# A change to a kernel

A Trainium2 kernel in Tile. Each change is traced through the code before it is run; then its result is given, and at the end why.

## The inputs

From the reference program:

~~~python
D_MODEL = 1024
BATCH = 1
SEQ = 1024
DEPTH = 1
MEM_LEN = 256
EPS = 1e-6
GLA_HEADS = 4
GLA_DK = 64
GLA_DV = 128
GLA_RANK = 16
GLA_TAU = 16.0
GLA_CHUNK = 64
SWA_HEADS = 8
SWA_KV_HEADS = 2
SWA_DH = 64
WINDOW = 128
REL_BUCKETS = 32
REL_MAX_DIST = 128
CROSS_HEADS = 4
CROSS_DH = D_MODEL // CROSS_HEADS
D_FF = 2816
CONV_WIDTH = 3
GLA_KW = GLA_HEADS * GLA_DK
GLA_VW = GLA_HEADS * GLA_DV
SWA_QW = SWA_HEADS * SWA_DH
SWA_KVW = SWA_KV_HEADS * SWA_DH
D_MIX = GLA_VW + SWA_QW
IN_SPLITS = (GLA_KW, GLA_KW, GLA_VW, GLA_VW, GLA_RANK, SWA_QW, SWA_KVW, SWA_KVW)
D_IN = 2320
kernel_name = "hybrid_gla_swa_parallel_heads"
_drawn_inputs = setup_inputs
def setup_inputs(seed: int = 0) -> dict:
    key = jax.random.key(seed)
    ks = jax.random.split(key, 24)
    f32 = jnp.float32
    def nrm(k, shape, scale):
        return jax.random.normal(k, shape, f32) * scale
    def gain(k, shape):
        return 1.0 + 0.02 * jax.random.normal(k, shape, f32)
    return {
        "x": nrm(ks[0], (BATCH, SEQ, D_MODEL), 1.0),
        "mem": nrm(ks[1], (BATCH, MEM_LEN, D_MODEL), 1.0),
        "norm_mix": gain(ks[2], (DEPTH, D_MODEL)),
        "w_in": nrm(ks[3], (DEPTH, D_MODEL, D_IN), D_MODEL ** -0.5),
        "w_alpha": nrm(ks[4], (DEPTH, GLA_RANK, GLA_KW), GLA_RANK ** -0.5),
        "b_alpha": nrm(ks[5], (DEPTH, GLA_KW), 0.1),
        "gla_gain": gain(ks[6], (DEPTH, GLA_DV)),
        "rel_bias": nrm(ks[7], (REL_BUCKETS, SWA_HEADS), 0.5),
        "sinks": nrm(ks[8], (DEPTH, SWA_HEADS), 0.5),
        "w_out": nrm(ks[9], (DEPTH, D_MIX, D_MODEL), D_MIX ** -0.5),
        "norm_cross": gain(ks[10], (DEPTH, D_MODEL)),
        "norm_mem": gain(ks[11], (DEPTH, D_MODEL)),
        "w_q_c": nrm(ks[12], (DEPTH, D_MODEL, D_MODEL), D_MODEL ** -0.5),
        "w_k_c": nrm(ks[13], (DEPTH, D_MODEL, D_MODEL), D_MODEL ** -0.5),
        "w_v_c": nrm(ks[14], (DEPTH, D_MODEL, D_MODEL), D_MODEL ** -0.5),
        "w_o_c": nrm(ks[15], (DEPTH, D_MODEL, D_MODEL), D_MODEL ** -0.5),
        "norm_ffn": gain(ks[16], (DEPTH, D_MODEL)),
        "w_up": nrm(ks[17], (DEPTH, D_MODEL, 2 * D_FF), D_MODEL ** -0.5),
        "conv_w": nrm(ks[18], (DEPTH, CONV_WIDTH, 2 * D_FF), CONV_WIDTH ** -0.5),
        "conv_b": nrm(ks[19], (DEPTH, 2 * D_FF), 0.01),
        "w_down": nrm(ks[20], (DEPTH, D_FF, D_MODEL), D_FF ** -0.5),
        "norm_final": gain(ks[21], (D_MODEL,)),
    }
def setup_inputs(seed=0):
    import zlib
    import numpy as np
    out = dict(_drawn_inputs(seed))
    spreads = {}
    factors = {'norm_mix': 3.032,
     'b_alpha': 2.792,
     'gla_gain': 6.208,
     'sinks': 28.939,
     'norm_cross': 8.0,
     'norm_mem': 8.0,
     'norm_ffn': 12.017,
     'conv_b': 24.029,
     'norm_final': 7.523}
    for name, (base, spread) in spreads.items():
        noise = np.random.default_rng([zlib.crc32(name.encode()), seed]).standard_normal(out[name].shape)
        drawn = base * np.exp(spread * noise) if base else spread * noise
        out[name] = __import__('jax').numpy.asarray(drawn.astype(out[name].dtype))
    for name, factor in factors.items():
        out[name] = (out[name] * factor).astype(out[name].dtype)
    return out
~~~

## The kernel

This version passes the check below. Parts that the changes do not touch are left out, as marked.

~~~python
import itertools
import math
from contextlib import ExitStack, contextmanager
import numpy as np
import concourse.bass as bass
import concourse.tile as tile
from concourse import mybir
from concourse.masks import make_identity
F32 = mybir.dt.float32
F32R = mybir.dt.float32r
BF16 = mybir.dt.bfloat16
I32 = mybir.dt.int32
AF = mybir.ActivationFunctionType
ALU = mybir.AluOpType
PSUM = bass.MemoryType.PSUM
DRAM = bass.MemoryType.DRAM
P = 128
T = 1024
D = 1024
NT = T // P
NK = D // P
MEM = 256
# ... lines 23 to 26 left out
NREL = 383
NW = 6
NPLAIN = 2
AHEAD = 2
# ... lines 31 to 44 left out
class Layer:
# ... lines 46 to 62 left out
    def stage(self, shape=(P, NK, P)):
        return self.wnew("st", shape, F32, 3)
# ... lines 65 to 73 left out
    def bank(self, role):
        return self.psum.tile([P, 512], F32, name=self.name("ps" + role), tag=role, bufs=self.roles[role])
    def split(self, src, hi, lo, gain=None):
        nc = self.nc
        if gain is None:
            h = nc.scalar.copy(out=hi, in_=src)
            l = nc.vector.tensor_tensor(out=lo, in0=src, in1=hi.bitcast(F32), op=ALU.subtract)
        else:
            h = nc.scalar.mul(out=hi, in_=src, mul=gain)
            l = nc.vector.scalar_tensor_tensor(out=lo, in0=src, scalar=gain, in1=hi.bitcast(F32),
                                               op0=ALU.mult, op1=ALU.subtract)
        return h, l
    def load(self, pieces, shape=(P, NK, P), alloc=None, parts=1, gains=None):
        st = self.fetch(pieces, shape)
        if gains is not None:
            self.nc.vector.tensor_tensor(out=st, in0=st, in1=gains.unsqueeze(2).to_broadcast(list(shape)),
                                         op=ALU.mult)
# ... lines 91 to 93 left out
        for c in range(0, shape[1], n):
            self.split(st[:, c:c + n], hi[:, c:c + n], lo[:, c:c + n])
        return hi, lo
    def fetch(self, pieces, shape=(P, NK, P)):
        st = self.stage(shape)
        for dst, src in pieces:
            self.fetched = self.nc.sync.dma_start(out=dst(st), in_=src)
        return st
    @staticmethod
    def columns(w, c0):
        return [(lambda t: t, w.rearrange("(kt p) c -> p kt c", p=P)[:, :, c0:c0 + P])]
    def load_cols(self, w, c0, gains=None):
        return self.load(self.columns(w, c0), gains=gains)
    def mm3(self, out, lh, ll, rh, rl, start, stop):
        mm = self.nc.tensor.matmul
        mm(out, lhsT=lh, rhs=rh, start=start, stop=False)
        mm(out, lhsT=lh, rhs=rl, start=False, stop=False)
        mm(out, lhsT=ll, rhs=rh, start=False, stop=stop)
    def proj_t(self, w, act, evac, order=range(NK), role="F"):
        hi, lo = w
        order = list(order)
        for h in range(2):
# ... lines 116 to 119 left out
            evac(slice(512 * h, 512 * h + 512), ps)
# ... lines 121 to 127 left out
    def rsqrt_steps(self, dst, ssq, n, width):
# ... lines 129 to 132 left out
        def guess():
            nc.vector.tensor_scalar(out=v, in0=ssq, scalar1=1.0 / n, scalar2=EPS, op0=ALU.mult, op1=ALU.add)
            nc.scalar.activation(out=t, in_=v, func=AF.Ln)
            nc.scalar.activation(out=y, in_=t, func=AF.Exp, scale=-0.5)
        def newton():
            nc.vector.tensor_tensor(out=t, in0=y, in1=y, op=ALU.mult)
            nc.vector.tensor_tensor(out=t, in0=t, in1=v, op=ALU.mult)
            nc.vector.tensor_scalar(out=t, in0=t, scalar1=-0.5, scalar2=1.5, op0=ALU.mult, op1=ALU.add)
            nc.vector.tensor_tensor(out=dst, in0=y, in1=t, op=ALU.mult)
        return guess, newton
    def sumsq(self, src, acc, n):
        junk = self.const.tile([P, T], BF16, name=self.name("junk"), tag="junk", bufs=1)
        self.nc.scalar.activation(out=junk[:, :n], in_=src, func=AF.Square, accum_out=acc)
    def broadcast_rows(self, cols, bc, halves=(0, 1), role="O"):
        nc = self.nc
        for h in halves:
            ps = self.bank(role)
            for i in range(4):
                nc.tensor.matmul(ps[:, i * P:(i + 1) * P], rhs=self.ident, start=True, stop=True,
                                 lhsT=cols[:, 4 * h + i:4 * h + i + 1].to_broadcast([P, P]))
            nc.scalar.copy(out=bc[:, 512 * h:512 * h + 512], in_=ps)
    def rstd_half(self, r, sq, half):
        ps = self.bank("O")
        for i in range(4 * half, 4 * half + 4):
            self.nc.tensor.matmul(ps[:, i:i + 1], lhsT=sq[:, i * P:(i + 1) * P], rhs=self.ones[:, 0:1],
                                  start=True, stop=True)
        sl = slice(4 * half, 4 * half + 4)
# ... lines 160 to 169 left out
    def act_set(self, s, after):
        with self.tc.issue_after(after.ins):
            self.nc.scalar.preload_act_table_set(s)
    def constants(self):
# ... lines 174 to 179 left out
        rows = [("norm_mix", a["norm_mix"], 8), ("norm_mem", a["norm_mem"], 8), ("norm_cross", a["norm_cross"], 8),
                ("norm_ffn", a["norm_ffn"], 8), ("gla_gain", a["gla_gain"], 1), ("conv_b", a["conv_b"], 44),
# ... lines 182 to 185 left out
        self.vec_at = 0
    def vectors(self, group, new, queue):
        nc, base = self.nc, self.vec_at
        v = new("vrows", [P, P], bufs=2)
        at = 0
        for nm, src, n in group:
            queue.dma_start(out=v[at:at + n, :], in_=src.rearrange("o (n p) -> (o n) p", p=P))
            self.col[nm] = base + at
            at += n
        ps = self.bank("O")
        nc.tensor.transpose(ps[:, :at], v[:at, :], self.ident[:at, :at])
        nc.vector.tensor_copy(out=self.vec[:, base:base + at], in_=ps[:, :at])
# ... lines 198 to 209 stand in the diff
        return self.vec[:, c:c + n]
    def v(self, nm, i=0):
        c = self.col[nm] + i
        return self.vec[:, c:c + 1]
    def swa_bias(self, new):
        nc, a = self.nc, self.a
        oh = new("prob", [BUCKETS + 1, NREL], bufs=4)
        nc.sync.dma_start(out=oh, in_=a["onehot"])
        rel = self.small("rel", [BUCKETS + 1, 8], bufs=1)
        nc.vector.memset(rel[BUCKETS:BUCKETS + 1], NEG)
        nc.sync.dma_start(out=rel[:BUCKETS], in_=a["rel_bias"])
        ps = self.bank("O")
# ... lines 222 to 227 left out
        for g in range(2):
            hs = slice(4 * g, 4 * g + 4)
            nc.sync.dma_start(out=skew[hs].rearrange("h (q i) -> h q i", i=NREL),
                              in_=line[hs].unsqueeze(1).to_broadcast([4, P, NREL]))
        src = skew[:, 127:127 + P * (NREL - 1)].rearrange("h (q i) -> q h i", i=NREL - 1)
        self.bias = [new("bias", [P, 4, 256], bufs=2) for _ in range(2)]
        for g in range(2):
            nc.sync.dma_start(out=self.bias[g], in_=src[:, 4 * g:4 * g + 4, 0:256])
# ... lines 236 to 245 left out
        nc.vector.tensor_scalar(out=self.nsink, in0=self.sink, scalar1=-1.0, scalar2=None, op0=ALU.mult)
# ... lines 247 to 263 left out
        parts = [[new("wg", [P, 3, MEM], F32R, 8) for _ in range(2)] for _ in range(3)]
# ... lines 265 to 275 left out
    def memory_parts(self, new):
# ... lines 277 to 281 left out
        weights, banks, keys = {}, [], []
        def room():
            return new("la", [P, 2, 512], F32R, 2)
        def save(t, src, ds, part):
            def high():
                nc.scalar.copy(out=t[:, 0], in_=src)
            def low():
                nc.vector.tensor_tensor(out=t[:, 1], in0=src, in1=t[:, 0].bitcast(F32), op=ALU.subtract)
                for q, d in enumerate(ds):
                    dst = d.rearrange("p (s x m) -> p s x m", s=2, x=2)[:, :, part]
                    nc.gpsimd.dma_start(out=dst, in_=t[:, :, q * MEM:(q + 1) * MEM].bitcast(F32))
            return high, low
        def prepare(n):
            if n < 8:
                c, k = 2 * (n // 4), 2 * (n % 4)
                shape, pieces = (P, 2, 512), [(lambda t: t, wv[:, k:k + 2, 256 * c:256 * c + 512])]
            else:
                shape, pieces = (P, NK, P), self.columns(a["w_k_c"][0], (n - 8) * P)
            st = self.fetch(pieces, shape)
            def high():
                weights[n] = self.wslot("wh", shape), self.wslot("wl", shape)
                nc.scalar.copy(out=weights[n][0], in_=st)
            def low():
                nc.vector.tensor_tensor(out=weights[n][1], in0=st, in1=weights[n][0].bitcast(F32), op=ALU.subtract)
            return high, low
        def multiply(n):
            wh, wl = weights.pop(n)
            if n < 8:
                c, k = 2 * (n // 4), 2 * (n % 4)
                if k == 0:
                    banks[:] = [self.bank("O") for _ in range(2)]
                for i in range(2):
                    tk = slice(i * P, (i + 1) * P)
                    for q in range(2):
                        self.mm3(banks[i], mh[k + q][:, tk], ml[k + q][:, tk], wh[:, q], wl[:, q], k + q == 0,
                                 k + q == NK - 1)
                if k < NK - 2:
                    return []
                (h0, l0), (h1, l1) = (save(room(), banks[i], (v_d[c], v_d[c + 1]), i) for i in range(2))
# ... lines 321 to 334 left out
    def load_row(self, i, keep, new):
        t = keep("gr", (P, T), bufs=4) if i < 4 else new("prob", (P, T), bufs=4)
        self.nc.sync.dma_start(out=t, in_=self.a["x"][0, i * P:(i + 1) * P, :])
        return t
    def save_x(self, new):
        self.xt_d = self.dram.tile([NK, P, T], F32, name="xt_d")
        for k, (hi, lo) in enumerate(self.x):
            for h in range(2):
                sl = slice(512 * h, 512 * h + 512)
# ... lines 344 to 346 left out
    def row_weights(self, cols, ks=range(NK), alloc=None):
# ... lines 348 to 351 left out
        for g in range(ks.start, ks.stop, step):
            m = min(step, ks.stop - g)
            pieces, at = [], 0
            for c0, c in cols:
                pieces.append((lambda t, at=at, c=c: t[:, :, at:at + c], w[:, g:g + m, c0:c0 + c]))
                at += c
# ... lines 358 to 361 left out
    def row_tile(self, i, weights, evac, role="F"):
        n, hs, ls = weights
        ps = self.bank(role)
        tk = slice(i * P, (i + 1) * P)
        for k, (xh, xl) in enumerate(self.x):
            self.mm3(ps[:, :n], xh[:, tk], xl[:, tk], hs[k], ls[k], k == 0, k == NK - 1)
        evac(i, ps)
    def rows_a(self, keep, new):
        nc = self.nc
        self.ga = keep("ga", [P, NT, 16])
        self.sv = new("sv", [P, NT, P])
        self.gva = keep("gva", [P, NT, P])
        def evac(i, ps):
            r = self.rstd[:, i:i + 1]
            nc.scalar.mul(out=self.ga[:, i], in_=ps[:, 0:16], mul=r)
            for d, c in ((self.sv, 16), (self.gva, 144)):
                nc.vector.tensor_scalar(out=d[:, i], in0=ps[:, c:c + P], scalar1=r, scalar2=None, op0=ALU.mult)
# ... lines 379 to 381 left out
        def load_weights(k0, k1):
            st, at = self.stage((P, k1 - k0, n)), 0
            for c0, c in cols:
                nc.sync.dma_start(out=st[:, :, at:at + c], in_=w[:, k0:k1, c0:c0 + c])
                at += c
            return st
        hs, ls = [None] * NK, [None] * NK
        def split_weights(st, k0, k1):
            hi, lo = (self.wslot("w", (P, k1 - k0, n)) for _ in range(2))
            for k in range(k0, k1):
                hs[k], ls[k] = hi[:, k - k0], lo[:, k - k0]
                self.split(st[:, k - k0], hs[k], ls[k], self.v("norm_mix", k))
        xr = [self.load_row(0, keep, new)]
        st = [load_weights(0, 3), load_weights(3, 6)]
        xr.append(self.load_row(1, keep, new))
        st.append(load_weights(6, 8))
        xr += [self.load_row(i, keep, new) for i in range(2, NT)]
# ... lines 399 to 404 left out
        def transposed(i, k):
            tk = slice(i * P, (i + 1) * P)
            ps = self.bank("S").rearrange("p (k t) -> p k t", k=4)
            for q in range(4):
                nc.tensor.transpose(ps[:, q], xr[i][:, (k + q) * P:(k + q + 1) * P], self.ident)
            self.split(ps, xh[:, k:k + 4, tk], xl[:, k:k + 4, tk])
# ... lines 411 to 414 left out
        def products(ps, i, ks):
            tk = slice(i * P, (i + 1) * P)
            for k in ks:
                self.mm3(ps[:, :n], xh[:, k, tk], xl[:, k, tk], hs[k], ls[k], k == 0, k == NK - 1)
        e = mybir.EngineType
        with self.tc.manual_schedule(engines={e.PE, e.DVE, e.Activation}):
            transposed(0, 0)
            split_weights(st[0], 0, 3)
            transposed(0, 4)
            for i in range(NT):
                ps = self.bank("FO"[i % 2])
                cuts = (0, 3, 6, NK) if i == 0 else (0, NK)
                for k0, k1 in zip(cuts, cuts[1:]):
                    if i == 0 and k0:
                        split_weights(st[k0 // 3], k0, k1)
# ... lines 430 to 440 left out
    def rows_b(self, new, weights, between):
        n, hs, ls = weights
        self.gvb = [new("gvb", [P, 2, 384], bufs=4) for _ in range(NT // 2)]
        def part(ps, i, ks):
            tk = slice(i * P, (i + 1) * P)
            for k in ks:
                xh, xl = self.x[k]
                self.mm3(ps[:, :n], xh[:, tk], xl[:, tk], hs[k], ls[k], k == 0, k == NK - 1)
        def evac(i, ps):
            self.nc.vector.tensor_scalar(out=self.gvb[i // 2][:, i % 2], in0=ps[:, :n],
                                         scalar1=self.rstd[:, i:i + 1], scalar2=None, op0=ALU.mult)
# ... lines 452 to 457 left out
        for i in range(3, NT):
            b = self.bank("F")
            part(b, i, range(NK))
            evac(i, b)
            next(between, None)
    def gla_v(self, i, h):
        return self.gva[:, i] if h == 0 else self.gvb[i // 2][:, i % 2, P * (h - 1):P * h]
    def gate_silu(self, after):
        with self.tc.issue_after(after.ins):
            for t in self.gr:
                last = self.nc.scalar.activation(out=t, in_=t, func=AF.Silu)
        self.act_set(EXP_LN, last)
    def cols_in(self, t, w, scale):
        for _ in self.cols_parts(t, w, scale):
            pass
        return t
    def cols_parts(self, t, w, scale):
        hi, lo = w
        for h in range(2):
            sl = slice(512 * h, 512 * h + 512)
            ps = self.bank("F")
# ... lines 479 to 481 left out
            self.nc.vector.scalar_tensor_tensor(out=t[:, sl], in0=ps, scalar=scale, in1=self.rstd_bc[:, sl],
                                                op0=ALU.mult, op1=ALU.mult)
            yield
    def cols_gla(self, keep):
        w = self.a["w_in"][0]
        self.gk, self.gq, self.gr = [], [], []
        first = [self.load_cols(w, 256, self.mix_gains(0, NK))]
        def parts():
            for tiles, tag, c0, n, scale in ((self.gk, "gk", 256, 2, 1.0), (self.gq, "gq", 0, 2, 0.125),
                                             (self.gr, "gr", 1024, 4, 1.0)):
                for t in range(n):
                    dst = keep(tag, bufs=n)
                    tiles.append(dst)
                    weights = first.pop(0) if first else None
                    if weights is None and tiles is self.gk:
                        with self.tc.issue_after(self.masked.ins):
                            weights = self.load_cols(w, c0 + P * t, self.mix_gains(0, NK))
                    elif weights is None:
                        weights = self.load_cols(w, c0 + P * t, self.mix_gains(0, NK))
                    yield from self.cols_parts(dst, weights, scale)
# ... lines 502 to 511 left out
    def gla_gates(self, keep, new):
# ... lines 513 to 520 left out
        nc.vector.tensor_tensor(out=wal[64:96], in0=wf[64:96], in1=wal[64:96].bitcast(F32), op=ALU.subtract)
# ... lines 522 to 526 left out
        nc.vector.tensor_tensor(out=gs[:, :, 32:48], in0=self.ga, in1=gs[:, :, 0:16].bitcast(F32), op=ALU.subtract)
        at = new("prob", [96, T], F32R, 4)
        halves = [slice(0, 512), slice(512, 1024)]
        for h in range(2):
            ps = self.bank("S")
            for i in range(4):
                nc.tensor.transpose(ps[:96, i * P:(i + 1) * P], gs[:, 4 * h + i].bitcast(F32), self.ident)
            nc.vector.tensor_copy(out=at[:, halves[h]], in_=ps[:96])
        self.la = [keep("gr", bufs=4) for _ in range(2)]
        self.b = [keep("gr", bufs=4) for _ in range(2)]
# ... lines 537 to 539 left out
        for t in range(2):
            e = new("prob", [P, T], bufs=4)
            for sl in halves:
                ps = self.bank("S")
                nc.tensor.matmul(ps, lhsT=wal[:, t * P:(t + 1) * P], rhs=at[:, sl], start=True, stop=True)
# ... lines 545 to 547 left out
                nc.vector.scalar_tensor_tensor(out=self.la[t][:, sl], in0=ps, scalar=0.0, in1=e[:, sl], op0=ALU.min,
                                               op1=ALU.subtract)
            nc.vector.tensor_tensor_scan(out=self.b[t], data0=run, data1=self.la[t], initial=0.0, op0=ALU.mult,
# ... lines 551 to 554 left out
    def gla_decay_keys(self, keep):
        nc = self.nc
        self.ke = keep("ke", [P, 4, 2, 256])
        for t in range(2):
            b, d = self.chunks(self.b[t]), self.la[t]
            nc.vector.tensor_tensor(out=self.chunks(d), in0=b[:, :, 63:64].to_broadcast([P, 16, 64]), in1=b,
                                    op=ALU.subtract)
            nc.scalar.activation(out=d, in_=d, func=AF.Exp, scale=1.0 / 16)
            nc.vector.tensor_tensor(out=d, in0=d, in1=self.gk[t], op=ALU.mult)
            en = self.ke[:, 2 * t:2 * t + 2].rearrange("p g i c -> p (g i c)")
            nc.scalar.activation(out=en, in_=self.b[t], func=AF.Exp, scale=-1.0 / 16)
            nc.vector.tensor_tensor(out=self.gk[t], in0=self.gk[t], in1=en, op=ALU.mult)
# ... lines 567 to 574 left out
    def gla_decay_queries(self, keep):
        nc = self.nc
        self.dec = keep("dec", [P, 2, 16])
        for t in range(2):
# ... lines 579 to 581 left out
            nc.vector.tensor_tensor(out=self.gq[t], in0=self.gq[t], in1=eb, op=ALU.mult)
    def swa_fill(self, keep):
        columns = self.cols_gla(keep)
        def parts():
            for n in range(16):
                if n == 4:
                    self.gla_decay_keys(keep)
                elif n in (6, 7):
                    for g in (2 * n - 12, 2 * n - 11):
                        self.gla_key_rows(g)
                elif n == 8:
                    self.gla_decay_queries(keep)
                next(columns)
                yield
        return parts()
    def gla(self, new, prepare, multiply):
        nc = self.nc
        mixes = self.swa_mix()
        high, low, out = {}, {}, {}
        def weights(*parts):
            for n in parts:
                high[n], low[n] = prepare(n)
                if 6 <= n < 14:
                    with self.tc.issue_after(self.fetched.ins):
                        next(mixes)
        def splits(*parts):
            weights(*parts)
            for n in parts:
                high[n]()
                low[n]()
        def parts(*which):
            for n in which:
                out[n] = multiply(n)
        def read(n):
            for f in out[n]:
# ... lines 617 to 634 stand in the diff
            states = self.gla_states(2, states[4], sums, new, newton)
# ... lines 636 to 643 stand in the diff
            parts(4, 5)
            weights(6)
            r, newton = self.gla_norm(po, new, high[6])
            states = self.gla_states(4, states[4], sums, new, newton)
            o = self.gla_scaled(po, r, new)
            low[6]()
# ... lines 650 to 659 stand in the diff
            weights(10)
            r, newton = self.gla_norm(po, new, high[10])
            states = self.gla_states(6, states[4], sums, new, newton)
            o = self.gla_scaled(po, r, new)
            low[10]()
            self.gla_mask(pa)
            read(8)
            read(9)
# ... lines 668 to 680 stand in the diff
            read(12)
            r, newton = self.gla_norm(po, new, high[15])
            low[15]()
            newton()
            read(13)
            o = self.gla_scaled(po, r, new)
            parts(15)
            read(14)
            read(15)
            gated = self.gla_gated(6, o, new)
            self.gla_split(6, gated)
        for u in range(2):
            for h in range(2):
# ... lines 694 to 696 left out
    def gla_state_sums(self, i):
        ps = [self.bank("S").rearrange("p (q t v) -> p q t v", q=2, t=2) for _ in range(2)]
        for q in range(2):
            for t in range(2):
                for c, p in ((0, 0), (1, 1), (0, 1), (1, 0)):
                    h = 2 * t + p
                    self.nc.tensor.matmul(ps[c][64 * p:64 * p + 64, q, t],
                                          lhsT=self.ke[64 * c:64 * c + 64, i // 2, q, 64 * h:64 * h + 64],
                                          rhs=self.gla_v(i + q, h)[64 * c:64 * c + 64], start=True, stop=True)
        return ps
    def gla_states(self, i, state, ps, new, between=None):
        nc = self.nc
        states = [state]
        for n in range(4):
            if n == 2 and between:
                between()
            nxt = new("S", [P, 2, P], bufs=5)
            for t in range(2):
                nc.vector.scalar_tensor_tensor(out=nxt[:, t], in0=state[:, t],
                                               scalar=self.dec[:, t, 2 * i + n:2 * i + n + 1],
                                               in1=ps[n % 2][:, n // 2, t], op0=ALU.mult, op1=ALU.add)
            state = nxt
            states.append(nxt)
# ... lines 720 to 755 stand in the diff
        for p in range(2):
            sq = new("lse", [P, 512], bufs=2).rearrange("p (n v) -> p n v", n=4)
            nc.scalar.activation(out=sq, in_=po[p], func=AF.Square)
            nc.vector.tensor_reduce(out=ssq[:, 4 * p:4 * p + 4], in_=sq, axis=mybir.AxisListType.X, op=ALU.add)
        if after:
            after()
        r = self.small("grs", [P, 8])
        guess, newton = self.rsqrt_steps(r, ssq, P, 8)
        guess()
        return r, newton
    def gla_scaled(self, po, r, new):
        o = [new("o", [P, 4, P], bufs=2) for _ in range(2)]
        for n in range(4):
            for p in range(2):
                self.scaled = self.nc.scalar.mul(out=o[p][:, n], in_=po[p][:, n], mul=r[:, 4 * p + n:4 * p + n + 1])
        return o
    def gla_gated(self, i, o, new):
        nc = self.nc
        tk = slice(i * P, (i + 2) * P)
        gated = []
        for u in range(2):
            pt = self.bank("S").rearrange("p (t q) -> p t q", t=2)
            for t in range(2):
# ... lines 779 to 787 stand in the diff
        sl = slice((i % 4) * P, (i % 4 + 2) * P)
        for u in range(2):
            hi, lo = self.og[u][i // 4]
            self.split(gated[u], hi[:, :, sl], lo[:, :, sl])
    def swa(self, new, fill):
        nc = self.nc
        self.ow_d = self.dram.tile([2, 2, 2, P, T], F32, name="ow_d")
        with self.tc.manual_schedule(engines={mybir.EngineType.PE}):
            probs, last = self.swa_softmax(0, new)
            for b in range(NT):
                done = probs
                if b < NT - 1:
                    probs, last = self.swa_softmax(b + 1, new)
                next(fill)
                pts = self.swa_transposed(b, done, new)
                next(fill)
                self.swa_values(b, pts, new)
        return last
# ... lines 806 to 809 left out
    def swa_softmax(self, b, new):
        nc = self.nc
        q = slice(b * P, (b + 1) * P)
        k0, nk = self.swa_keys(b)
        off = 256 - nk
        ps = [[self.bank("S").rearrange("p (t k) -> p t k", t=2) for _ in range(2)] for _ in range(2)]
        for u in range(2):
            for t in range(2):
                for g in range(2):
                    pr = slice(64 * g, 64 * g + 64)
                    nc.tensor.matmul(ps[u][g][:, t, :nk], lhsT=self.sq[2 * u + t][pr, q], rhs=self.sk[pr, k0:k0 + nk],
                                     start=True, stop=True)
        probs = []
        for u in range(2):
# ... lines 824 to 834 left out
            us = slice(4 * u, 4 * u + 4)
            nc.vector.scalar_tensor_tensor(out=nm, in0=mx, scalar=-1.0, in1=self.nsink[:, us], op0=ALU.mult,
                                           op1=ALU.min)
            den = self.small("den", [P, 4])
            for n in range(4):
                last = nc.scalar.activation(out=prob[:, n, :nk], in_=prob[:, n, :nk], func=AF.Exp,
# ... lines 841 to 843 left out
            last = nc.scalar.activation(out=es, in_=es, func=AF.Exp)
            nc.vector.tensor_tensor(out=den, in0=den, in1=es, op=ALU.add)
            nc.vector.reciprocal(out=den, in_=den)
            for n in range(4):
                nc.vector.tensor_scalar(out=prob[:, n, :nk], in0=prob[:, n, :nk], scalar1=den[:, n:n + 1],
                                        scalar2=None, op0=ALU.mult)
            probs.append(prob)
        return probs, last
    def swa_transposed(self, b, probs, new):
        nc = self.nc
        out = []
        for j in range(self.swa_keys(b)[1] // P):
            for g in range(2):
                pp = self.bank("S").rearrange("p (n q) -> p n q", n=4)
# ... lines 858 to 864 left out
    def swa_values(self, b, pts, new):
# ... lines 866 to 868 left out
        po = self.bank("O")
        for j in range(nb):
            for g in range(2):
                nc.tensor.matmul(po[64 * g:64 * g + 64], lhsT=self.sv[:, k0 // P + j, 64 * g:64 * g + 64],
                                 rhs=pts[2 * j + g], start=j == 0, stop=j == nb - 1)
        ow = [new("pts", [P, 512], F32R, 9) for _ in range(2)]
        self.split(po, *ow)
        for s, t in enumerate(ow):
            for u in range(2):
                dst = self.ow_d[s, u, b // 4].rearrange("p (t q) -> p t q", t=2)[:, :, (b % 4) * P:(b % 4 + 1) * P]
                src = t[:, 256 * u:256 * u + 256].bitcast(F32).rearrange("p (t q) -> p t q", t=2)
                nc.gpsimd.dma_start(out=dst, in_=src)
# ... lines 881 to 889 left out
    def mix_out(self, new, hcnew, o8):
        nc, a = self.nc, self.a
        tt = nc.vector.tensor_tensor
        sub, add = ALU.subtract, ALU.add
        t0, t1 = slice(0, 512), slice(512, 1024)
# ... lines 895 to 898 left out
        parts = {}
        ss = self.bc_tile("ss")
        def block(n, q, src):
# ... lines 902 to 904 left out
            self.split(src, hi, lo)
            self.qa.setdefault(n, []).append((hi, lo))
        for j in range(NK):
            c = slice(j * P, (j + 1) * P)
# ... lines 909 to 935 left out
            with self.tc.issue_after(self.turned.ins), self.tc.issue_after(self.scaled.ins):
# ... lines 937 to 946 left out
    def out_operands(self, new, hcnew):
        tt = self.nc.vector.tensor_tensor
        t0, t1 = slice(0, 512), slice(512, 1024)
# ... lines 950 to 957 left out
        def split(n, q, at, sl):
            hi, lo = pair(n, q)
            for i in range(2):
                self.split(self.oc[at + q + i][:, sl], hi[:, i], lo[:, i])
# ... lines 962 to 968 left out
        sub = ALU.subtract
# ... lines 970 to 1010 left out
    def query_sums(self, new):
        tiles = {n: [[new("sx", [P, 2, 512], F32R, 12) for _ in range(2)] for _ in range(2)] for n in ("s2", "s1", "s4")}
        for n, at, sl in (("s1", 4, slice(512, 1024)), ("s2", 0, slice(512, 1024)), ("s4", 4, slice(0, 512))):
# ... lines 1014 to 1020 left out
    def query_weights(self, h, new, b22=None):
# ... lines 1022 to 1028 left out
    def query_pair(self, weights, order, banks, tmp, o8, between=iter(())):
        nc, mm = self.nc, self.nc.tensor.matmul
# ... lines 1031 to 1037 left out
        ps, first = {}, order[1] == "4"
# ... lines 1039 to 1082 left out
    def scores(self, q, kt, g):
        ps = self.bank("S").rearrange("p (i k) -> p i k", i=2)
        for i in range(2):
            tk = slice((2 * g + i) * P, (2 * g + i + 1) * P)
# ... lines 1087 to 1089 left out
    def softmax(self, ps, g, cpnew):
# ... lines 1091 to 1094 left out
        pr = cpnew("cp", [P, 2, MEM], bufs=3)
# ... lines 1096 to 1103 left out
    def queries(self, new, tmp, cpnew, kvnew, o8):
        nc = self.nc
        q_d = self.dram.tile([2, 2, 2, P, T], F32, name="q_d")
        keep = lambda: kvnew("kt", [P, 2, 2, MEM], F32R)
        weights = self.query_weights(2, new, keep())
        sums = self.query_sums(new)
# ... lines 1110 to 1130 left out
    def cross(self, new, cpnew, o8, hcnew, q, q_d, probs, kt):
        nc, a = self.nc, self.a
        self.oc = []
        kts, vms, parts = {0: kt}, {}, {}
# ... lines 1135 to 1143 left out
        def transposed(h, g):
            if (h, g // 2) not in parts:
                parts[h, g // 2] = [new("pt", [P, 2, 512], F32R, 4) for _ in range(2)]
            pt = self.bank("TO"[g % 2]).rearrange("p (k q) -> p k q", k=2)
            pr = probs.pop((h, g))
# ... lines 1149 to 1198 left out
        first = self.out_first(plain, o8, lambda tag, shape, bufs: cpnew("cp", shape, bufs=3))
# ... lines 1200 to 1208 left out
        weights = self.out_weights(1, new)
# ... lines 1210 to 1213 left out
        for _ in early:
            pass
        for _ in middle():
# ... lines 1217 to 1247 left out
        for _ in range(2):
# ... lines 1249 to 1273 left out
    def out_pair(self, j, weights, h, tmp, role, order, between):
        nc = self.nc
        tt, mm = nc.vector.tensor_tensor, nc.tensor.matmul
# ... lines 1277 to 1280 left out
        at = dict(zip(order, (0, 1, 0, 2, 0, 2, 0) if j == 1 else (0, 1, 2, 0, 1, 2, 0)))
# ... lines 1282 to 1326 left out
    def cross_out(self, new, tmp, o8, weights, bc):
# ... lines 1328 to 1331 left out
        last = NK // 2 - 1
# ... lines 1333 to 1377 left out
        between = {0: lambda: self.rstd_half(rf, self.ss, 0), 1: lambda: next(g), 2: lambda: self.rstd_half(rf, self.ss, 1),
# ... lines 1379 to 1410 left out
        for to, t, of, u in ((x1, t1, x0, t1), (x0, t1, x0, t0), (x0, t0, x1, t1), (x1, t0, x0, t0)):
# ... lines 1412 to 1415 left out
        for n, half in which:
# ... lines 1417 to 1425 left out
    def up_plain(self, w, new, us=None):
# ... lines 1427 to 1440 left out
    def block_weights(self, w, cg, cv, wnew, halves, t14_first=False, by_dma=False):
        nc = self.nc
        tt = nc.vector.tensor_tensor
        src = w.rearrange("(kt p) c -> p kt c", p=P)
# ... lines 1445 to 1448 left out
        def parts(t, slot):
            hi, lo = slot(), slot()
            self.parted, _ = self.split(t, hi, lo)
            return [(hi[:, c:c + 4], lo[:, c:c + 4]) for c in range(0, t.shape[1], 4)]
# ... lines 1453 to 1536 left out
    def ffn_up(self, j, us, new):
# ... lines 1538 to 1540 left out
        last = nc.scalar.activation(out=yg, in_=yg, func=AF.Silu)
# ... lines 1542 to 1544 left out
    def down_loads(self, pre, hcnew):
# ... lines 1546 to 1551 left out
        def fetch(x, key, k, tile, count):
            x[key][k:k + count] = [tile[:, q] for q in range(count)]
            if x is a:
                src = self.g_d[n * key[1] + k:n * key[1] + k + count, :, 512 * key[0]:512 * key[0] + 512]
                src = src.rearrange("k p t -> p k t")
            else:
                src = self.a["w_down"][0, (n * key[0] + k) * P:(n * key[0] + k + count) * P,
# ... lines 1559 to 1573 left out
    def ffn_down(self, pre, hcnew):
        nc, n = self.nc, NJ // 2
        tt = nc.vector.tensor_tensor
        sub, add, mult = ALU.subtract, ALU.add, ALU.mult
# ... lines 1578 to 1586 left out
        def operand(src, new=None):
# ... lines 1588 to 1593 left out
        def product(ps, left, right, first, before=(), later=(), ops=(), tail=1, end=None):
            lows = {}
            def step(i, k, g, w):
                tk = slice(i * P, (i + 1) * P)
# ... lines 1598 to 1666 left out
        def finish(t, r, done, dc, todo, tc, queue=nc.gpsimd):
            def one():
# ... lines 1669 to 1710 left out
        def s1(k):
            mark = lows[max(k, AHEAD)]
# ... lines 1713 to 1727 left out
        before = [snapshot(x[i], c22[i], 4 + i, 1) for i in range(4)]
# ... lines 1729 to 1779 left out
    def run(self):
# ... lines 1781 to 1784 left out
        with xs:
            self.xnew = xs.enter_context(self.pool("xpool", "right"))
            with self.pool("keep") as keep:
                psums.enter_context(self.banks(F=2, S=4, O=2))
                self.constants()
                with self.pool("p1") as new:
# ... lines 1791 to 1800 left out
                    first = self.row_weights([(640, 384)], range(4))
# ... lines 1802 to 1819 left out
        with self.banks(F=3, S=3, T=1, O=1):
# ... lines 1821 to 1833 left out
            with self.pool("a", "right") as anew, self.pool("u", "right") as new, ExitStack() as wxs:
                with o8s:
                    with sqs:
# ... lines 1837 to 1839 left out
                        plain, first = self.plain_weights(1, hcnew), plain
# ... lines 1841 to 1890 left out
~~~

## The check

Each version is built for the chip and then run in the instruction-level simulator with its race detector on. The run must end, and the outputs must be finite and agree with the reference within bounds. A version can fail by a data race, a semaphore race, a deadlock, NaN or inf, wrong values, a read of memory that it has not written, or a refusal by the build. The simulator fills memory that was never written with NaN and refuses most reads of bytes that still belong to an earlier tile. Tile gives a tile its slot at its first write; tiles of one tag take their slots in the order in which the code first writes them, while other ready work may be reordered; a deadlock over slots is found when the kernel is built.

## Change 1, to the kernel above

~~~diff
--- before.py
+++ after.py
@@ -198,12 +198,13 @@
         self.vec_at += at
     def masks(self, keep):
         nc = self.nc
-        m = keep("mask", [P, P], F32)
-        self.mask_att = keep("mask_att", [P, P], I32)
+        m = keep("mask", [P, 64], F32)
+        self.mask_att = keep("mask_att", [P, 64], I32)
         nc.gpsimd.memset(m, 1.0)
-        nc.gpsimd.memset(m[0:64, 64:128], 0.0)
-        nc.gpsimd.affine_select(out=m, in_=m, pattern=[[1, P]], compare_op=ALU.is_ge, fill=0.0, base=0,
-                                channel_multiplier=-1)
+        for c in range(2):
+            half = m[64 * c:64 * c + 64]
+            nc.gpsimd.affine_select(out=half, in_=half, pattern=[[1, 64]], compare_op=ALU.is_ge, fill=0.0, base=0,
+                                    channel_multiplier=-1)
         nc.vector.tensor_copy(out=self.mask_att, in_=m)
     def mix_gains(self, k, n):
         c = self.col["norm_mix"] + k
@@ -617,18 +618,20 @@
                 f()
         self.og = [[tuple(self.xnew("x", [P, 2, 512], F32R, 16) for _ in range(2)) for _ in range(2)]
                    for _ in range(2)]
-        self.att2 = new("att", [P, 2, 4, P])
+        self.att2 = new("att", [P, 2, 4, 64])
         nc.gpsimd.memset(self.att2, 0.0)
         state = new("S", [P, 2, P], bufs=5)
         nc.gpsimd.memset(state, 0.0)
         with self.tc.manual_schedule(engines={mybir.EngineType.DVE, mybir.EngineType.Activation}):
             splits(0, 1, 2)
             sums, pa = self.gla_state_sums(0), self.gla_attention(0)
+            self.gla_mask(pa)
             states = self.gla_states(0, state, sums, new)
-            self.gla_mask(pa)
-            parts(0, 1)
+            parts(0)
+            po = self.gla_inside(0)
+            parts(1)
             splits(3, 4)
-            po = self.gla_products(0, states)
+            self.gla_across(0, po, states)
             sums, pa = self.gla_state_sums(2), self.gla_attention(2)
             parts(2, 3)
             r, newton = self.gla_norm(po, new)
@@ -636,8 +639,9 @@
             o = self.gla_scaled(po, r, new)
             self.gla_mask(pa)
             splits(5)
+            po = self.gla_inside(2)
             gated = self.gla_gated(0, o, new)
-            po = self.gla_products(2, states)
+            self.gla_across(2, po, states)
             sums, pa = self.gla_state_sums(4), self.gla_attention(4)
             read(3)
             self.gla_split(0, gated)
@@ -650,10 +654,12 @@
             self.gla_mask(pa)
             splits(7)
             gated = self.gla_gated(2, o, new)
-            parts(6, 7)
+            parts(6)
+            po = self.gla_inside(4)
+            parts(7)
             self.gla_split(2, gated)
             splits(8, 9)
-            po = self.gla_products(4, states)
+            self.gla_across(4, po, states)
             sums, pa = self.gla_state_sums(6), self.gla_attention(6)
             read(7)
             parts(8, 9)
@@ -668,13 +674,14 @@
             splits(11)
             gated = self.gla_gated(4, o, new)
             parts(10, 11)
+            po = self.gla_inside(6)
             splits(12)
             parts(12)
             read(10)
             self.gla_split(4, gated)
             splits(13)
             read(11)
-            po = self.gla_products(6, states)
+            self.gla_across(6, po, states)
             splits(14)
             parts(13, 14)
             weights(15)
@@ -720,36 +727,41 @@
         return states
     def gla_attention(self, i):
         nc = self.nc
-        pa = [self.bank("S").rearrange("p (n i) -> p n i", n=4) for _ in range(2)]
-        for q in range(2):
-            tk = slice((i + q) * P, (i + q + 1) * P)
-            for h in range(4):
-                t, p = h // 2, h % 2
-                pr = slice(64 * p, 64 * p + 64)
-                nc.tensor.matmul(pa[p][:, 2 * q + t], lhsT=self.gk[t][pr, tk], rhs=self.gq[t][pr, tk],
-                                 start=True, stop=True)
-        return pa
-    def gla_mask(self, pa):
-        mask = self.mask_att.unsqueeze(1).to_broadcast([P, 4, P])
-        for p in range(2):
-            self.nc.vector.copy_predicated(out=self.att2[:, p], mask=mask, data=pa[p])
-    def gla_products(self, i, states):
-        mm = self.nc.tensor.matmul
-        po = [self.bank("F").rearrange("p (n v) -> p n v", n=4) for _ in range(2)]
-        for q in range(2):
-            for t in range(2):
-                for p in range(2):
-                    first = q == t == 0
-                    mm(po[p][:, 2 * q + t], lhsT=self.att2[:, p, 2 * q + t], rhs=self.gla_v(i + q, 2 * t + p),
-                       start=first, stop=False, skip_group_check=not first)
+        pa = [self.bank("S")[:, :256].rearrange("p (n i) -> p n i", n=4) for _ in range(2)]
         for q in range(2):
             for t in range(2):
                 for c, p in ((0, 0), (1, 1), (0, 1), (1, 0)):
                     pr = slice(64 * p, 64 * p + 64)
                     c0 = (i + q) * P + 64 * c
-                    mm(po[p][64 * c:64 * c + 64, 2 * q + t], lhsT=self.gq[t][pr, c0:c0 + 64],
-                       rhs=states[2 * q + c][pr, t], start=False, stop=True, skip_group_check=q + t > 0)
+                    nc.tensor.matmul(pa[p][64 * c:64 * c + 64, 2 * q + t], lhsT=self.gk[t][pr, c0:c0 + 64],
+                                     rhs=self.gq[t][pr, c0:c0 + 64], start=True, stop=True)
+        return pa
+    def gla_mask(self, pa):
+        mask = self.mask_att.unsqueeze(1).to_broadcast([P, 4, 64])
+        for p in range(2):
+            self.nc.vector.copy_predicated(out=self.att2[:, p], mask=mask, data=pa[p])
+    def gla_inside(self, i):
+        po = [self.bank("F").rearrange("p (n v) -> p n v", n=4) for _ in range(2)]
+        for q in range(2):
+            for t in range(2):
+                for c, p in ((0, 0), (1, 1), (0, 1), (1, 0)):
+                    first, d, pr = q == t == 0, c ^ p, slice(64 * c, 64 * c + 64)
+                    self.inside = self.nc.tensor.matmul(
+                        po[p][64 * d:64 * d + 64, 2 * q + t], lhsT=self.att2[pr, p, 2 * q + t],
+                        rhs=self.gla_v(i + q, 2 * t + p)[pr], start=first, stop=False, skip_group_check=not first)
         return po
+    def gla_across(self, i, po, states):
+        for q in range(2):
+            for t in range(2):
+                for c, p in ((0, 0), (1, 1), (0, 1), (1, 0)):
+                    pr = slice(64 * p, 64 * p + 64)
+                    c0, d = (i + q) * P + 64 * c, c ^ p
+                    mm = self.nc.tensor.matmul(po[p][64 * d:64 * d + 64, 2 * q + t], lhsT=self.gq[t][pr, c0:c0 + 64],
+                                               rhs=states[2 * q + c][pr, t], start=False, stop=True,
+                                               skip_group_check=q + t > 0)
+                    if q == t == c == p == 0:
+                        after = mybir.DependencyInfo(mybir.DependencyClass.Sync, mybir.DependencyReason.DATA)
+                        self.tc.add_manual_dep(mm.ins, self.inside.ins.name, after, reason="one row tile at a time")
     def gla_norm(self, po, new, after=None):
         nc = self.nc
         ssq = self.small("gssq", [P, 8])
@@ -779,9 +791,14 @@
                 for q in range(2):
                     self.turned = nc.tensor.transpose(pt[:, t, q * P:(q + 1) * P], o[t][:, 2 * q + u], self.ident)
             g = new("eb", [P, 2, 2 * P], bufs=2)
-            for t in range(2):
-                nc.vector.scalar_tensor_tensor(out=g[:, t], in0=pt[:, t], scalar=self.v("gla_gain"),
-                                               in1=self.gr[2 * u + t][:, tk], op0=ALU.mult, op1=ALU.mult)
+            def gate(out, src, gr):
+                nc.vector.scalar_tensor_tensor(out=out, in0=src, scalar=self.v("gla_gain"), in1=gr, op0=ALU.mult,
+                                               op1=ALU.mult)
+            gate(g[:, 0], pt[:, 0], self.gr[2 * u][:, tk])
+            turned = [x.rearrange("p (q c i) -> p c q i", q=2, c=2)
+                      for x in (g[:, 1], pt[:, 1], self.gr[2 * u + 1][:, tk])]
+            for c in range(2):
+                gate(turned[0][:, c], turned[1][:, 1 - c], turned[2][:, c])
             gated.append(g)
         return gated
     def gla_split(self, i, gated):
~~~

### Trace

1. Hunks in order.
- `masks`: `m` and `mask_att` shrink from [128,128] to [128,64]. The `memset(m[0:64, 64:128], 0.0)` goes, and two `affine_select` calls run on partitions 0:64 and 64:128.
- `gla`: `att2` becomes [128,2,4,64]. `gla_mask` moves ahead of the first `gla_states`. `gla_products` splits into `gla_inside` (allocates two "F" banks, F=2) and a later `gla_across`, at i = 0, 2, 4, 6.
- `gla_attention`: `pa[p]` is the first 256 columns of an "S" bank, written by 64×64 matmuls on partitions `64c:64c+64`.
- `gla_inside` and `gla_across`: output on partitions `64d:64d+64`, `d = c ^ p`, plus one manual Sync edge.
- `gla_gated`: the odd heads undo the chunk swap through the view `p c q i`.

2. Mask. Is the causal mask right on the upper half? The old call with `channel_multiplier=-1`, `base=0` keeps elements where column − partition ≥ 0. With c = 1 the operand starts at partition 64. If the channel index counts from the operand's start, the half is the same triangle as c = 0. If it counts from partition 0, every element fails (63 − 64 < 0) and the half is all zero. The Trainium skill does not say which, so this stays open. The memset covers all 128 partitions, and Tile orders it before both selects. `tensor_copy` writes all of `mask_att` before any use.

3. Attention values. For q = t = 0, i = 0, the pairs (c,p) give: (0,0) writes `pa[0][0:64, 0]` from head 0, tokens 0:64; (1,1) writes `pa[1][64:128, 0]`, tokens 64:128; (0,1) writes `pa[1][0:64, 0]`; (1,0) writes `pa[0][64:128, 0]`. After q, t in 0..1, all four column blocks on both halves of both banks are written. At i = 6, q = 1, c = 1, c0 = 960 and the slice ends at 1024, the end of T. Each matmul has `start=True, stop=True`; clearing bits leaves earlier data in place. Bank p is only written by row tile p (`pr = 64p`), so no two row tiles share a bank.

4. `gla_mask`. `mask` is [128,4,64] I32 in SBUF, `data` is [128,4,64] in PSUM, `out=self.att2[:, p]` matches. That is one PSUM tensor input on VectorE, all starting at partition 0. Masked-out entries keep the zeros of `memset(self.att2, 0.0)`, because the mask is the same on every trip. At i = 0 the mask now precedes `gla_states`, and both read banks written by `gla_state_sums(0), gla_attention(0)` one line above: two plus two "S" banks against S=4, as before.

5. `gla_inside` values. `lhsT=att2[pr, p, 2q+t]` is [64 keys of chunk c, 64 queries], and `rhs=gla_v(i+q, 2t+p)[pr]` is [64 tokens of chunk c, 128]. Both start at partition 64c. The result is [64 queries of chunk c, 128], placed at 64d. For p = 0, d = c. For p = 1 the chunks are swapped: c = 0 goes to 64:128 and c = 1 to 0:64.

6. Accumulation flags. `first` is true for all four matmuls at q = t = 0. In `po[0]` these are d = 0 (from (0,0)) and d = 1 (from (1,0)); in `po[1]` d = 0 (from (1,1)) and d = 1 (from (0,1)). Each pair covers different quadrants, and the Trainium skill, "PSUM — Partial Sum Buffer", states that a first matmul clears bits only over the bank and the quadrants it writes. Later column blocks find clear bits and overwrite. `gla_across` uses the same `d = c ^ p` with `start=False`, so it adds onto the matching chunk's rows. The sums are consistent.

7. Row tiles in `gla_inside`. Do two row tiles write one bank? Here `pr = slice(64 * c, 64 * c + 64)`, so the row tile follows c, while the bank follows p. At q = t = 0:
- (0,0): row tile 0, bank `po[0]`, partitions 0:64
- (1,1): row tile 64, bank `po[1]`, partitions 0:64
- (0,1): row tile 0, bank `po[1]`, partitions 64:128
- (1,0): row tile 64, bank `po[0]`, partitions 64:128

The second and third matmuls write bank `po[1]` from different row tiles back to back, with no wait between them. The same holds for the fourth and the next (0,0) in `po[0]`. However, each bank × quadrant always has one row tile: `po[1][0:64]` only c = 1, `po[1][64:128]` only c = 0. The PSUM page already cited quotes the vendor as barring different row tiles from one bank at once, yet records the measured collision per bank × quadrant and finds other pairings clean across quadrants. By quadrant the loop is clean; by whole bank it is a possible conflict.

8. From `gla_inside` to `gla_across`. In `gla_across` the row tile is 64p. For `po[0]` that is row tile 0 on both halves, while `gla_inside` wrote `po[0][64:128]` from row tile 64. For `po[1]` it is row tile 64, while `po[1][64:128]` came from row tile 0. These are different row tiles on the same bank × quadrant, so a wait is needed. The line `add_manual_dep(mm.ins, self.inside.ins.name, after, ...)` of class Sync ties the first across matmul to the last inside matmul. `self.inside` is the last matmul of the `gla_inside` just before, on all four trips. The Trainium skill, "TensorE: Matmul & The Clock Gate", states that matmuls start and end in queue order. The edge covers the other inside and across matmuls only if they stay on their own side of it. Across (1,0) on `po[0][64:128, 0]` also has its own write-after-write on the same bytes. The hazard is closed for the order as written.

9. "F" slots. `gla_inside(2)` allocates two banks after `gla_scaled(po, r, new)` has read the old `po`, so both slots are releasable. `gla_inside(4)` and `gla_inside(6)` likewise follow `gla_scaled`. `multiply` for n < 8 uses "O". Its n ≥ 8 branch is left out, and `parts(12)` now runs while `po` of trip 6 is live. `att2` is masked before each inside call: `gla_mask(pa)` precedes `gla_inside` at 2, 4 and 6, and the next mask comes after.

10. Undoing the swap. Norm and scale work per partition, so the swap passes through `o[1]`. After the transpose, `pt[:, 1]` column q·128 + d·64 + i holds chunk c = 1 − d. The view `p (q c i) -> p c q i` makes `turned[1][:, 1-c]` the columns with d = 1 − c, which is chunk c, written to `g[:, 1]` at chunk c and multiplied by `gr[2u+1]` at chunk c. Each view is [128,2,64] with steps 128 and 1, inside the row. c = 0, 1 fills all of `g[:, 1]`. One PSUM input, SBUF operands at partition 0.

11. Weighing. Values, flags, indices and slots trace correctly. The riskiest new access is `gla_inside` writing one bank from two row tiles; `d = c ^ p` keeps each quadrant to a single row tile, and the manual Sync edge covers the switch to `gla_across`. A conflict judged by whole bank remains possible, ahead of the open channel index in step 2. No fault is certain, so the forecast is a pass.

Verdict before the run: it passes the check (chance of passing: 66 in 100).

### Result

The version failed with a data race.

~~~text
PsumBankConflict: PSUM bank conflict (core 0): PE WRITE(psF474_2729) and the earlier PE WRITE(psF474_2729) both use PSUM bank 6, partitions 64-95, and nothing orders them: the earlier instruction is PE instruction #1402 and engine PE is only synchronized with PE instructions through #1375. PSUM collision: two Tensor Engine matmuls from different row tiles (stationary operands at SBUF partitions 0 and 64, tiling mode 64x64) write the same PSUM bank quadrant (partitions 64-127 and 64-127) without ordering. The PE array runs different row tiles of one tiling mode concurrently; on trn2 this is NRT error 1004 (PSUM_COLLISION) at 4 or more fp32 columns per matmul and silently wrong sums at 1-2 columns.
Prior Instruction I-2744 :  PE Matmult out=[dt.float32@psF474_2729_set+33152:[[512, 64], [1, 128]]] in=[dt.float32@gvb422_2372_set+640:[[768, 64], [1, 128]], dt.float32@att452_2640_set+448:[[512, 64], [1, 64]]] start_tensor_calc=False stop_tensor_calc=False tile_size=(64, 64) tile_position=(0, 64) 
Current Instruction I-2772 :  PE Matmult out=[dt.float32@psF474_2729_set+32768:[[512, 64], [1, 128]]] in=[dt.float32@S453_2642_set+16384:[[256, 64], [1, 128]], dt.float32@gq238_1449_set+65536:[[1024, 64], [1, 64]]] start_tensor_calc=False stop_tensor_calc=True tile_size=(64, 64) tile_position=(64, 64) 
~~~

## Why change 1 failed

Another version passed the same check. Against the failing version (the hunks that bear on the fault; 6 others are left out):

~~~diff
--- before.py
+++ after.py
@@ -630,8 +632,7 @@
             parts(0)
             po = self.gla_inside(0)
             parts(1)
-            splits(3, 4)
-            self.gla_across(0, po, states)
+            self.gla_across(0, po, states, splits(3, 4))
             sums, pa = self.gla_state_sums(2), self.gla_attention(2)
             parts(2, 3)
             r, newton = self.gla_norm(po, new)
@@ -750,7 +750,7 @@
                         po[p][64 * d:64 * d + 64, 2 * q + t], lhsT=self.att2[pr, p, 2 * q + t],
                         rhs=self.gla_v(i + q, 2 * t + p)[pr], start=first, stop=False, skip_group_check=not first)
         return po
-    def gla_across(self, i, po, states):
+    def gla_across(self, i, po, states, between):
         for q in range(2):
             for t in range(2):
                 for c, p in ((0, 0), (1, 1), (0, 1), (1, 0)):
@@ -760,8 +760,9 @@
                                                rhs=states[2 * q + c][pr, t], start=False, stop=True,
                                                skip_group_check=q + t > 0)
                     if q == t == c == p == 0:
-                        after = mybir.DependencyInfo(mybir.DependencyClass.Sync, mybir.DependencyReason.DATA)
-                        self.tc.add_manual_dep(mm.ins, self.inside.ins.name, after, reason="one row tile at a time")
+                        info = mybir.DependencyInfo(mybir.DependencyClass.Sync, mybir.DependencyReason.DATA)
+                        for a, b in ((between, self.inside), (mm, between)):
+                            self.tc.add_manual_dep(a.ins, b.ins.name, info, reason="one row tile of a bank at a time")
     def gla_norm(self, po, new, after=None):
         nc = self.nc
         ssq = self.small("gssq", [P, 8])
~~~

The message reports two matmuls from different row tiles writing partitions 64-127 of one "F" bank with no wait. I-2744, tile position (0, 64), reads `att` at offset 448 and `gvb`, which fits the last (c,p) = (0,1) matmul of `gla_inside` (q = t = 1): rows `64 * c` = 0, bank `po[1]`, d = 1. I-2772, tile position (64, 64), reads `gq` and `S`. With p = 1 and d = 1, c is 0, so it is the first (0,1) matmul of `gla_across`. `gla_products` used all 128 rows for the product of `att2`; its 64×64 row tiles are new, while the products with `states` already ran on 64-row tiles.

The only guard was `add_manual_dep(mm.ins, self.inside.ins.name, ...)`, from TensorE to TensorE. The message shows PE synchronized only through #1375 while the earlier matmul is #1402, so that edge gave no completion wait before I-2772.

The deciding rule comes from the message and from the Trainium skill, "PSUM — Partial Sum Buffer": writes from different row tiles of one tiling mode into one bank × quadrant collide unless software synchronizes them. These outputs are 128 fp32 columns wide, which falls under the message's "4 or more fp32 columns per matmul" (a chip was not run).

The repair chains `(between, self.inside), (mm, between)` through what `splits(3, 4)` returns. The changed `splits` is among the hunks left out, but the printed one issues a ScalarE copy (`high`) and a VectorE subtract (`low`) for each part. With `between` one of these, both edges cross engines, so the first across matmul starts only after the last inside matmul completes. This cures the reported conflict.

The trace in hindsight. Step 8 found the right pair, "`po[1][64:128]` came from row tile 0", and then closed it wrongly: "The hazard is closed for the order as written." It assumed without checking that a Sync edge between two TensorE instructions yields a completion wait. Both ends, `mm.ins` and `self.inside.ins`, are printed as `nc.tensor.matmul` calls. The skill page on TensorE cited there also states that row tiles run concurrently, starting about 4 ns apart, so ending in order does not prevent overlap. The added remark on "its own write-after-write on the same bytes" is likewise TensorE against TensorE and closes nothing. Step 11 then named `gla_inside` alone as the riskiest access and repeated the false claim that "the manual Sync edge covers the switch to `gla_across`".

The printed hunks of the passing version leave the whole-bank concern of step 7 in place; whether its masks, and so the open channel index of step 2, are unchanged is not printed. The message judges by quadrant, while the vendor's wording names the whole bank; that case on the chip is not run.

To carry over. When a change makes matmuls from different row tiles of one tiling mode write the same PSUM bank × quadrant, check that a completion wait or an explicit drain separates them. Here a manual edge from TensorE to TensorE gave none, and the version with a chain through an instruction from `splits`, which works on ScalarE and VectorE, passed.
